# Starting credits on the expert loop's `expert_mm` and `added` semaphores, with the waits of all engines renumbered

A Trainium2 kernel in raw Bass, reviewed for correctness before it was run.

## The reference

~~~python
import jax, jax.numpy as jnp
from jax import lax
import numpy as np
D_MODEL = 1024
BATCH = 1
SEQ = 256
DEPTH = 2
N_MEM = 256
N_EVEN = (DEPTH + 1) // 2
N_ODD = DEPTH // 2
EPS = 1e-6
ROPE_THETA = 10000.0
GLA_HEADS = 4
GLA_DK = D_MODEL // 16
GLA_DV = D_MODEL // 8
GLA_GATE_RANK = 16
GLA_TAU = 16.0
GLA_CHUNK = 64
SB_HEADS = 8
SB_DH = D_MODEL // 16
SB_Q_BLOCK = 128
MOBA_HEADS = 8
MOBA_DH = D_MODEL // 16
MOBA_BLOCK = 256
MOBA_TOPK = 3
MOBA_Q_BLOCK = 64
RG_WIDTH = D_MODEL // 2
RG_BLOCKS = 8
RG_BDIM = RG_WIDTH // RG_BLOCKS
RG_CONV = 4
RG_C = 8.0
XA_HEADS = 4
XA_DH = D_MODEL // 8
PEER_HEADS = 8
PEER_NKEYS = 128
PEER_N = PEER_NKEYS * PEER_NKEYS
PEER_DQ = D_MODEL // 4
PEER_TOPK = 16
PEER_T_BLOCK = 128
EVEN_WIDTHS = (GLA_HEADS * GLA_DK, GLA_HEADS * GLA_DK, GLA_HEADS * GLA_DV, GLA_HEADS * GLA_DV,
               GLA_GATE_RANK, SB_HEADS * SB_DH, SB_HEADS * SB_DH, SB_HEADS * SB_DH)
EVEN_IN = sum(EVEN_WIDTHS)
EVEN_OUT = GLA_HEADS * GLA_DV + SB_HEADS * SB_DH
ODD_WIDTHS = (MOBA_HEADS * MOBA_DH, MOBA_HEADS * MOBA_DH, MOBA_HEADS * MOBA_DH, RG_WIDTH, RG_WIDTH)
ODD_IN = sum(ODD_WIDTHS)
ODD_OUT = MOBA_HEADS * MOBA_DH + RG_WIDTH
kernel_name = "hybrid_gla_sb_moba_rglru_peer"
def _split(z, widths):
    offs, acc = [], 0
    for w in widths[:-1]:
        acc += w
        offs.append(acc)
    return jnp.split(z, offs, axis=-1)
def rmsnorm(x, g):
    xf = x.astype(jnp.float32)
    y = xf * lax.rsqrt(jnp.mean(xf * xf, axis=-1, keepdims=True) + EPS)
    return (y * g.astype(jnp.float32)).astype(x.dtype)
def rope_tables(positions, dh):
    inv_freq = ROPE_THETA ** (-jnp.arange(0, dh, 2, dtype=jnp.float32) / dh)
    ang = positions.astype(jnp.float32)[..., None] * inv_freq
    return jnp.cos(ang)[:, :, None, :], jnp.sin(ang)[:, :, None, :]
def apply_rope(t, cos, sin):
    tf = t.astype(jnp.float32)
    t1, t2 = jnp.split(tf, 2, axis=-1)
    return jnp.concatenate([t1 * cos - t2 * sin, t2 * cos + t1 * sin], axis=-1).astype(t.dtype)
def gla_attention(q, k, v, log_a):
    B, S, H, DK = q.shape
    DV = v.shape[-1]
    C = GLA_CHUNK
    NC = S // C
    def to_chunks(t):
        return t.reshape(B, NC, C, H, t.shape[-1]).transpose(1, 0, 3, 2, 4)
    qc, kc, vc, gc = to_chunks(q * (DK ** -0.5)), to_chunks(k), to_chunks(v), to_chunks(log_a)
    causal = jnp.tril(jnp.ones((C, C), dtype=bool))[:, :, None]
    def step(state, inp):
        qi, ki, vi, gi = inp
        b = jnp.cumsum(gi.astype(jnp.float32), axis=-2)
        o_inter = jnp.einsum('bhtk,bhkv->bhtv', qi * jnp.exp(b), state)
        diff = b[:, :, :, None, :] - b[:, :, None, :, :]
        decay = jnp.exp(jnp.where(causal, diff, -jnp.inf))
        scores = jnp.einsum('bhtk,bhsk,bhtsk->bhts', qi, ki, decay)
        o_intra = jnp.einsum('bhts,bhsv->bhtv', scores, vi)
        b_last = b[:, :, -1:, :]
        k_dec = ki * jnp.exp(b_last - b)
        state = state * jnp.exp(b_last[:, :, 0, :, None]) + jnp.einsum('bhsk,bhsv->bhkv', k_dec, vi)
        return state, o_inter + o_intra
    state0 = jnp.zeros((B, H, DK, DV), jnp.float32)
    _, out = lax.scan(step, state0, (qc, kc, vc, gc))
    return out.transpose(1, 0, 3, 2, 4).reshape(B, S, H, DV).astype(v.dtype)
def stick_breaking_attention(q, k, v):
    B, S, H, D = q.shape
    NQ = S // SB_Q_BLOCK
    qb = q.reshape(B, NQ, SB_Q_BLOCK, H, D).transpose(1, 0, 3, 2, 4)
    kt = k.transpose(0, 2, 1, 3)
    vt = v.transpose(0, 2, 1, 3)
    kpos = jnp.arange(S)
    def block(args):
        qi, i = args
        qpos = i * SB_Q_BLOCK + jnp.arange(SB_Q_BLOCK)
        past = kpos[None, :] < qpos[:, None]
        z = jnp.einsum('bhqd,bhsd->bhqs', qi, kt).astype(jnp.float32) * (D ** -0.5)
        log_beta = jax.nn.log_sigmoid(z)
        log_rem = jnp.where(past, -jax.nn.softplus(z), 0.0)
        after = lax.cumsum(log_rem, axis=3, reverse=True) - log_rem
        w = jnp.where(past, jnp.exp(log_beta + after), 0.0)
        return jnp.einsum('bhqs,bhsd->bhqd', w.astype(vt.dtype), vt)
    out = lax.map(block, (qb, jnp.arange(NQ)))
    return out.transpose(1, 0, 3, 2, 4).reshape(B, S, H * D)
def moba_attention(q, k, v):
    B, S, H, D = q.shape
    NB = -(-S // MOBA_BLOCK)
    S_pad = NB * MOBA_BLOCK
    K_EFF = min(MOBA_TOPK, NB)
    pad = ((0, 0), (0, S_pad - S), (0, 0), (0, 0))
    kp = jnp.pad(k, pad).transpose(0, 2, 1, 3).reshape(B, H, NB, MOBA_BLOCK, D)
    vp = jnp.pad(v, pad).transpose(0, 2, 1, 3).reshape(B, H, NB, MOBA_BLOCK, D)
    k_mean = jnp.mean(kp.astype(jnp.float32), axis=3)
    NQ = S // MOBA_Q_BLOCK
    qb = q.reshape(B, NQ, MOBA_Q_BLOCK, H, D).transpose(1, 0, 3, 2, 4)
    scale = D ** -0.5
    bi = jnp.arange(B)[:, None, None, None]
    hi = jnp.arange(H)[None, :, None, None]
    def block(args):
        qi, i = args
        qpos = i * MOBA_Q_BLOCK + jnp.arange(MOBA_Q_BLOCK)
        own = (i * MOBA_Q_BLOCK) // MOBA_BLOCK
        gate = jnp.einsum('bhqd,bhnd->bhqn', qi.astype(jnp.float32), k_mean)
        gate = jnp.where(jnp.arange(NB)[None, :] < own, gate, -jnp.inf)
        _, sel = lax.top_k(gate, K_EFF)
        valid = jnp.arange(K_EFF) < own
        kg = kp[bi, hi, sel]
        vg = vp[bi, hi, sel]
        s_sel = jnp.einsum('bhqd,bhqnsd->bhqns', qi, kg).astype(jnp.float32) * scale
        s_sel = jnp.where(valid[:, None], s_sel, -jnp.inf)
        k_own = lax.dynamic_index_in_dim(kp, own, axis=2, keepdims=False)
        v_own = lax.dynamic_index_in_dim(vp, own, axis=2, keepdims=False)
        s_own = jnp.einsum('bhqd,bhsd->bhqs', qi, k_own).astype(jnp.float32) * scale
        own_pos = own * MOBA_BLOCK + jnp.arange(MOBA_BLOCK)
        s_own = jnp.where(own_pos[None, :] <= qpos[:, None], s_own, -jnp.inf)
        Qb = qi.shape[2]
        logits = jnp.concatenate([s_sel.reshape(B, H, Qb, K_EFF * MOBA_BLOCK), s_own], axis=-1)
        p = jax.nn.softmax(logits, axis=-1).astype(v.dtype)
        p_sel = p[..., :K_EFF * MOBA_BLOCK].reshape(B, H, Qb, K_EFF, MOBA_BLOCK)
        p_own = p[..., K_EFF * MOBA_BLOCK:]
        return (jnp.einsum('bhqns,bhqnsd->bhqd', p_sel, vg)
                + jnp.einsum('bhqs,bhsd->bhqd', p_own, v_own))
    out = lax.map(block, (qb, jnp.arange(NQ)))
    return out.transpose(1, 0, 3, 2, 4).reshape(B, S, H * D)
def rg_lru(xb, conv_w, conv_b, wa, ba, wx, bx, lam):
    B, S, W = xb.shape
    xc = lax.conv_general_dilated(xb, conv_w[:, None, :].astype(xb.dtype), window_strides=(1,),
                                  padding=[(RG_CONV - 1, 0)],
                                  dimension_numbers=('NWC', 'WIO', 'NWC'),
                                  feature_group_count=W) + conv_b
    xf = xc.astype(jnp.float32)
    xg = xf.reshape(B, S, RG_BLOCKS, RG_BDIM)
    r = jax.nn.sigmoid(jnp.einsum('bsgi,gij->bsgj', xg, wa.astype(jnp.float32)).reshape(B, S, W) + ba)
    ig = jax.nn.sigmoid(jnp.einsum('bsgi,gij->bsgj', xg, wx.astype(jnp.float32)).reshape(B, S, W) + bx)
    log_a = -RG_C * r * jax.nn.softplus(-lam.astype(jnp.float32))
    a = jnp.exp(log_a)
    u = jnp.sqrt(-jnp.expm1(2.0 * log_a)) * (ig * xf)
    def combine(left, right):
        a1, b1 = left
        a2, b2 = right
        return a1 * a2, a2 * b1 + b2
    _, h = lax.associative_scan(combine, (a, u), axis=1)
    return h.astype(xb.dtype)
def even_mixer(h, w_in, gate_up, gate_b, gla_out_norm, w_out):
    B, S, _ = h.shape
    gq, gk, gv, gr, gg, sq, sk, sv = _split(h @ w_in, EVEN_WIDTHS)
    log_a = jax.nn.log_sigmoid((gg @ gate_up + gate_b).astype(jnp.float32)) / GLA_TAU
    a_out = gla_attention(gq.reshape(B, S, GLA_HEADS, GLA_DK), gk.reshape(B, S, GLA_HEADS, GLA_DK),
                          gv.reshape(B, S, GLA_HEADS, GLA_DV), log_a.reshape(B, S, GLA_HEADS, GLA_DK))
    a_out = rmsnorm(a_out, gla_out_norm).reshape(B, S, GLA_HEADS * GLA_DV) * jax.nn.silu(gr)
    shp = (B, S, SB_HEADS, SB_DH)
    b_out = stick_breaking_attention(sq.reshape(shp), sk.reshape(shp), sv.reshape(shp))
    return jnp.concatenate([a_out, b_out], axis=-1) @ w_out
def odd_mixer(h, cos, sin, w_in, q_norm, k_norm, conv_w, conv_b, wa, ba, wx, bx, lam, w_out):
    B, S, _ = h.shape
    mq, mk, mv, rx, rg = _split(h @ w_in, ODD_WIDTHS)
    shp = (B, S, MOBA_HEADS, MOBA_DH)
    q = apply_rope(rmsnorm(mq.reshape(shp), q_norm), cos, sin)
    k = apply_rope(rmsnorm(mk.reshape(shp), k_norm), cos, sin)
    c_out = moba_attention(q, k, mv.reshape(shp))
    d_out = rg_lru(rx, conv_w, conv_b, wa, ba, wx, bx, lam) * jax.nn.gelu(rg)
    return jnp.concatenate([c_out, d_out], axis=-1) @ w_out
def memory_cross_attention(xn, memn, wq, wkv, q_norm, k_norm, wo):
    B, S, _ = xn.shape
    M = memn.shape[1]
    q = rmsnorm((xn @ wq).reshape(B, S, XA_HEADS, XA_DH), q_norm)
    k, v = jnp.split(memn @ wkv, 2, axis=-1)
    k = rmsnorm(k.reshape(B, M, XA_HEADS, XA_DH), k_norm)
    v = v.reshape(B, M, XA_HEADS, XA_DH)
    s = jnp.einsum('bshd,bmhd->bhsm', q, k).astype(jnp.float32) * (XA_DH ** -0.5)
    p = jax.nn.softmax(s, axis=-1).astype(v.dtype)
    o = jnp.einsum('bhsm,bmhd->bshd', p, v).reshape(B, S, XA_HEADS * XA_DH)
    return o @ wo
def peer_ffn(xn, wq, subkeys, u, v):
    B, S, D = xn.shape
    T = B * S
    NT = T // PEER_T_BLOCK
    K = PEER_TOPK
    def block(xi):
        Tb = xi.shape[0]
        q = (xi @ wq).reshape(Tb, PEER_HEADS, 2, PEER_DQ // 2)
        s = jnp.einsum('thcd,hcnd->thcn', q, subkeys).astype(jnp.float32)
        s1, i1 = lax.top_k(s[:, :, 0], K)
        s2, i2 = lax.top_k(s[:, :, 1], K)
        cand = (s1[..., :, None] + s2[..., None, :]).reshape(Tb, PEER_HEADS, K * K)
        cidx = (i1[..., :, None] * PEER_NKEYS + i2[..., None, :]).reshape(Tb, PEER_HEADS, K * K)
        top_s, pos = lax.top_k(cand, K)
        eidx = jnp.take_along_axis(cidx, pos, axis=-1)
        g = jax.nn.softmax(top_s, axis=-1)
        ue = u[eidx]
        ve = v[eidx]
        act = jax.nn.gelu(jnp.einsum('td,thkd->thk', xi, ue).astype(jnp.float32), approximate=False)
        return jnp.einsum('thk,thkd->td', (g * act).astype(ve.dtype), ve)
    out = lax.map(block, xn.reshape(NT, PEER_T_BLOCK, D))
    return out.reshape(B, S, D)
def setup_inputs(seed: int = 0) -> dict:
    key = jax.random.key(seed)
    ks = iter(jax.random.split(key, 48))
    f32 = jnp.float32
    def nrm(shape, scale):
        return jax.random.normal(next(ks), shape, f32) * scale
    def gain(shape):
        return 1.0 + 0.02 * jax.random.normal(next(ks), shape, f32)
    x = jax.random.normal(next(ks), (BATCH, SEQ, D_MODEL), f32)
    mem = jax.random.normal(next(ks), (BATCH, N_MEM, D_MODEL), f32)
    offs = jax.random.randint(next(ks), (BATCH, 1), 0, 4096, dtype=jnp.int32)
    positions = offs + jnp.arange(SEQ, dtype=jnp.int32)[None, :]
    a_target = jax.random.uniform(next(ks), (N_ODD, RG_WIDTH), f32, minval=0.9, maxval=0.999)
    s_lam = a_target ** (1.0 / RG_C)
    lam = jnp.log(s_lam) - jnp.log1p(-s_lam)
    return {
        "x": x,
        "mem": mem,
        "positions": positions,
        "ev_norm": gain((N_EVEN, D_MODEL)),
        "ev_w_in": nrm((N_EVEN, D_MODEL, EVEN_IN), D_MODEL ** -0.5),
        "ev_gla_gate_up": nrm((N_EVEN, GLA_GATE_RANK, GLA_HEADS * GLA_DK), GLA_GATE_RANK ** -0.5),
        "ev_gla_gate_b": nrm((N_EVEN, GLA_HEADS * GLA_DK), 0.1),
        "ev_gla_out_norm": gain((N_EVEN, GLA_DV)),
        "ev_w_out": nrm((N_EVEN, EVEN_OUT, D_MODEL), EVEN_OUT ** -0.5),
        "od_norm": gain((N_ODD, D_MODEL)),
        "od_w_in": nrm((N_ODD, D_MODEL, ODD_IN), D_MODEL ** -0.5),
        "od_q_norm": gain((N_ODD, MOBA_DH)),
        "od_k_norm": gain((N_ODD, MOBA_DH)),
        "od_conv_w": nrm((N_ODD, RG_CONV, RG_WIDTH), RG_CONV ** -0.5),
        "od_conv_b": nrm((N_ODD, RG_WIDTH), 0.02),
        "od_gate_a_w": nrm((N_ODD, RG_BLOCKS, RG_BDIM, RG_BDIM), RG_BDIM ** -0.5),
        "od_gate_a_b": nrm((N_ODD, RG_WIDTH), 0.02),
        "od_gate_x_w": nrm((N_ODD, RG_BLOCKS, RG_BDIM, RG_BDIM), RG_BDIM ** -0.5),
        "od_gate_x_b": nrm((N_ODD, RG_WIDTH), 0.02),
        "od_lambda": lam,
        "od_w_out": nrm((N_ODD, ODD_OUT, D_MODEL), ODD_OUT ** -0.5),
        "xa_norm": gain((DEPTH, D_MODEL)),
        "xa_mem_norm": gain((DEPTH, D_MODEL)),
        "xa_wq": nrm((DEPTH, D_MODEL, XA_HEADS * XA_DH), D_MODEL ** -0.5),
        "xa_wkv": nrm((DEPTH, D_MODEL, 2 * XA_HEADS * XA_DH), D_MODEL ** -0.5),
        "xa_q_norm": gain((DEPTH, XA_DH)),
        "xa_k_norm": gain((DEPTH, XA_DH)),
        "xa_wo": nrm((DEPTH, XA_HEADS * XA_DH, D_MODEL), (XA_HEADS * XA_DH) ** -0.5),
        "ffn_norm": gain((DEPTH, D_MODEL)),
        "peer_wq": nrm((DEPTH, D_MODEL, PEER_HEADS * PEER_DQ), D_MODEL ** -0.5),
        "peer_subkeys": nrm((DEPTH, PEER_HEADS, 2, PEER_NKEYS, PEER_DQ // 2), (PEER_DQ // 2) ** -0.5),
        "peer_u": nrm((DEPTH, PEER_N, D_MODEL), D_MODEL ** -0.5),
        "peer_v": nrm((DEPTH, PEER_N, D_MODEL), PEER_HEADS ** -0.5),
    }
def reference(x, mem, positions,
              ev_norm, ev_w_in, ev_gla_gate_up, ev_gla_gate_b, ev_gla_out_norm, ev_w_out,
              od_norm, od_w_in, od_q_norm, od_k_norm, od_conv_w, od_conv_b,
              od_gate_a_w, od_gate_a_b, od_gate_x_w, od_gate_x_b, od_lambda, od_w_out,
              xa_norm, xa_mem_norm, xa_wq, xa_wkv, xa_q_norm, xa_k_norm, xa_wo,
              ffn_norm, peer_wq, peer_subkeys, peer_u, peer_v):
    cos, sin = rope_tables(positions, MOBA_DH)
    for l in range(DEPTH):
        if l % 2 == 0:
            e = l // 2
            x = x + even_mixer(rmsnorm(x, ev_norm[e]), ev_w_in[e], ev_gla_gate_up[e], ev_gla_gate_b[e],
                               ev_gla_out_norm[e], ev_w_out[e])
        else:
            o = l // 2
            x = x + odd_mixer(rmsnorm(x, od_norm[o]), cos, sin, od_w_in[o], od_q_norm[o], od_k_norm[o],
                              od_conv_w[o], od_conv_b[o], od_gate_a_w[o], od_gate_a_b[o],
                              od_gate_x_w[o], od_gate_x_b[o], od_lambda[o], od_w_out[o])
        x = x + memory_cross_attention(rmsnorm(x, xa_norm[l]), rmsnorm(mem, xa_mem_norm[l]),
                                       xa_wq[l], xa_wkv[l], xa_q_norm[l], xa_k_norm[l], xa_wo[l])
        x = x + peer_ffn(rmsnorm(x, ffn_norm[l]), peer_wq[l], peer_subkeys[l], peer_u[l], peer_v[l])
    return x
_drawn_inputs = setup_inputs
def setup_inputs(seed=0):
    import zlib
    import numpy as np
    out = dict(_drawn_inputs(seed))
    spreads = {}
    factors = {'od_norm': 3.729,
     'od_q_norm': 8.0,
     'od_k_norm': 8.0,
     'od_gate_a_b': 8.0,
     'od_gate_x_b': 8.0,
     'xa_norm': 4.266,
     'xa_mem_norm': 3.403,
     'xa_q_norm': 4.454,
     'xa_k_norm': 4.22}
    for name, (base, spread) in spreads.items():
        noise = np.random.default_rng([zlib.crc32(name.encode()), seed]).standard_normal(out[name].shape)
        drawn = base * np.exp(spread * noise) if base else spread * noise
        out[name] = __import__('jax').numpy.asarray(drawn.astype(out[name].dtype))
    for name, factor in factors.items():
        out[name] = (out[name] * factor).astype(out[name].dtype)
    return out
~~~

## The kernel before

This version passed the check below.

Parts that the change does not touch are left out, as marked.

~~~python
import math
from contextlib import ExitStack
import concourse.bass as bass
import numpy as np
from concourse import mybir
D = 1024
T = 256
M = 256
P = 128
KC = D // P
TT = T // P
LAYERS = 2
BANKS = 8
BANK = 512
EPS = 1e-6
GLA_H, GLA_DK, GLA_DV, GLA_RANK, GLA_TAU = 4, 64, 128, 16, 16.0
GLA_CHUNK = 64
SB_H, SB_D = 8, 64
MO_H, MO_D = 8, 64
RG_W, RG_CONV, RG_C = 512, 4, 8.0
RG_B = 64
XA_H, XA_D = 4, 128
PE_H, PE_K, PE_KEYS, PE_DQ = 8, 16, 128, 128
EXPERTS = PE_KEYS * PE_KEYS
PAIRS = PE_H * PE_K
EV = dict(gq=0, gk=256, gv=512, gr=1024, gg=1536, sq=1552, sk=2064, sv=2576)
OD = dict(mq=0, mk=512, mv=1024, rx=1536, rg=2048)
RING = 4
BLOCK = 4096
VECS = {}
# ... lines 31 to 37 left out
NVEC = sum(n for _, n in VECS.values())
LEVELS = [P >> i for i in range(8)]
CONSTS = {}
# ... lines 41 to 44 left out
NCONST = sum(n for _, n in CONSTS.values())
G = 8
TURNS = T // G
# ... lines 48 to 142 left out
def trunk(nc, d, out_d):
    F, I32, U32 = mybir.dt.float32, mybir.dt.int32, mybir.dt.uint32
    ACT, ALU, AX = mybir.ActivationFunctionType, mybir.AluOpType, mybir.AxisListType
    X = AX.X
    JOB = psum_jobs()
    BLOCKS = weight_blocks(d)
    AT = {name: b for b, (name, _, _) in enumerate(BLOCKS)}
    with ExitStack() as ctx:
        def sb(name, shape, dt=F):
            return ctx.enter_context(nc.sbuf_tensor(name, shape, dt))
        def sem(name):
            return ctx.enter_context(nc.semaphore(name))
# ... lines 155 to 256 left out
        psum = ctx.enter_context(nc.psum_tensor("psum", [P, BANKS, BANK], F))
# ... lines 258 to 306 left out
        weighed = sem("weighed")
        expert_mm = sem("expert_mm")
        added = sem("added")
        stored = sem("stored")
        block = ctx.enter_context(nc.Block())
        def full(eng, name):
            n = JOB[name]
            eng.wait_ge(psum_full[n % BANKS], n // BANKS + 1)
            return psum[:, n % BANKS, :]
        def bank_free(name):
            return psum_free[JOB[name] % BANKS]
        def copied(eng, *names):
            for name in names:
                n = JOB[name]
                eng.wait_ge(psum_free[n % BANKS], n // BANKS + 1)
        def parts(name, n):
            return [f"{name}{i}" for i in range(n)]
        def pairs(ap, n=T):
            return ap[:, 0:2 * n].rearrange("p (a t) -> p a t", t=n)
        NORM = {n: i + 1 for i, n in enumerate(["ev", "mem", "xa0", "ffn0", "od", "xa1", "ffn1"])}
        H = {n: i + 1 for i, n in enumerate(["ev", "xa0", "ffn0", "od", "xa1", "ffn1"])}
        HEAD = {"x0": 0, "m": XA_H, "x1": XA_H + MO_H}
        @block.sync
        def _(sp):
            sp.dma_start(xT[:], d["xT"]).then_inc(in_x, 16)
            sp.dma_start(cst[:], d["consts"]).then_inc(in_small, 16)
            sp.dma_start(vecs[:], d["vecs"]).then_inc(in_small, 16)
            sp.dma_start(w_gg[:], d["ev_w_in"][:, EV["gg"]:EV["gg"] + GLA_RANK]
                         .rearrange("(k p) n -> p k n", p=P)).then_inc(in_small, 16)
            sp.dma_start(gate_up[:], d["gate_up"]).then_inc(in_small, 16)
            def load(b):
                _, src, _ = BLOCKS[b]
                if b >= RING:
                    full(sp, BLOCKS[b - RING][2])
                dst = ring[:, b % RING, :]
                if len(src.shape) == 3:
                    dst = dst.rearrange("p (k n) -> p k n", n=src.shape[2])
                else:
                    dst = dst[:, 0:src.shape[1]]
                sp.dma_start(dst, src).then_inc(w_loaded[b % RING], 16)
            load(0)
            sp.dma_start(memT[:], d["memT"]).then_inc(in_mem, 16)
            for b in range(1, RING):
                load(b)
            sp.dma_start(w_rg[:], d["rg_gates"]).then_inc(in_mem, 16)
            sp.dma_start(sinT[:].bitcast(I32), d["positions"].to_broadcast([P, T])).then_inc(in_mem, 16)
            for b in range(RING, len(BLOCKS)):
                load(b)
            sp.wait_ge(added, LAYERS * TURNS)
            sp.dma_start(out_d, xT[:]).then_inc(stored, 16)
            sp.wait_ge(stored, 16)
        @block.tensor
        def _(pe):
            seen = [0]
            def job(name):
                n = JOB[name]
                assert n == seen[0], (name, n, seen[0])
                seen[0] += 1
                if n >= BANKS:
                    pe.wait_ge(psum_free[n % BANKS], n // BANKS)
                return psum[:, n % BANKS, :], psum_full[n % BANKS]
            def weights(name, shape3=None):
                b = AT[name]
                pe.wait_ge(w_loaded[b % RING], 16 * (b // RING + 1))
                n = shape3 or 512
                return ring[:, b % RING, :].rearrange("p (k n) -> p k n", n=n)
            def mm(out, lhsT, rhs, start=True, stop=True):
                return nc.tensor.matmul(out, lhsT, rhs, start=start, stop=stop)
            def features(name, w, col, rhs, nk=KC):
                o, done = job(name)
                for j in range(2):
                    for k in range(nk):
                        last = mm(o[:, j * T:(j + 1) * T], w[:, k, col + j * P:col + (j + 1) * P],
                                  rhs[:, k, :], k == 0, k == nk - 1)
                last.then_inc(done, 1)
                return last
            def rows(name, w, lhs, tile):
                o, done = job(name)
                for k in range(KC):
                    last = mm(o, lhs[:, k, tile * P:(tile + 1) * P], w[:, k, :], k == 0, k == KC - 1)
                last.then_inc(done, 1)
            def norm(name):
                pe.wait_ge(summed, NORM[name])
                o, done = job(f"norm_{name}")
                mm(o[:, 0:T], ones, red[:]).then_inc(done, 1)
            def memory(l):
                pe.wait_ge(mem_ready, l + 1)
                w = weights(f"xk{l}")
                for i in range(2):
                    features(f"xk{l}.{i}", w, 2 * P * i, mh)
# ... lines 397 to 449 left out
                    features(f"xo{l}.{i}", w, 2 * P * i, oT, XA_H)
            def project_out(kind):
                for b in range(2):
                    w = weights(f"{kind}_out{b}")
                    for i in range(2):
                        features(f"{kind}_out{2 * b + i}", w, 2 * P * i, mixT)
            def peer(l):
                norm(f"ffn{l}")
                pe.wait_ge(h_ready, H[f"ffn{l}"])
                for b in range(4):
                    w = weights(f"pq{l}{b}")
                    for i in range(2):
                        features(f"pq{l}.{2 * b + i}", w, 2 * P * i, hT)
                b = AT[f"sub{l}"]
                pe.wait_ge(w_loaded[b % RING], 16 * (b // RING + 1))
                sub = ring[:, b % RING, 0:16 * PE_KEYS].rearrange("p (c n) -> p c n", n=PE_KEYS)
                copied(pe, *parts(f"pq{l}.", 8))
                for t in range(TT):
                    for g in range(4):
                        o, done = job(f"ps{l}.{4 * t + g}")
                        for c in range(4):
                            last = mm(o[:, c * P:(c + 1) * P], qpT[:, 4 * g + c, t * P:(t + 1) * P],
                                      sub[:, 4 * g + c, :])
                        last.then_inc(done, 1)
                pe.wait_ge(routed, l + 1)
                o, done = job(f"pt{l}")
                for t in range(TT):
                    nc.tensor.transpose(o[:, t * P:(t + 1) * P], eidx[:, t, :], ident)
                    last = nc.tensor.transpose(o[:, T + t * P:T + (t + 1) * P], gates[:, t, :], ident)
                last.then_inc(done, 1)
                copied(pe, f"pt{l}")
                at, turn_at = l * T, l * TURNS
                def spread_x(i, j):
                    if j >= 2:
                        pe.wait_ge(dotted, G * i + (at + j - 1))
                    for c in range(KC):
                        last = nc.tensor.transpose(xb[j % 2][:, c * P:(c + 1) * P],
                                                   x_turn[:, c, j:j + 1].to_broadcast([P, P]), ident)
                    last.then_inc(spread, 1)
                with pe.Fori(0, TURNS) as i:
                    pe.wait_ge(turn_in, 2 * i + (2 * turn_at + 2))
                    pe.wait_ge(added, i + turn_at)
                    spread_x(i, 0)
                    for j in range(G):
                        if j + 1 < G:
                            spread_x(i, j + 1)
                        pe.wait_ge(weighed, G * i + (at + j + 1))
                        for c in range(KC):
                            last = mm(po[:, c, j:j + 1], slot[j][:, D + c * P:D + (c + 1) * P], wts[:, j:j + 1])
                        last.then_inc(expert_mm, 1)
            pe.wait_ge(in_small, 64)
            norm("ev")
            norm("mem")
            pe.wait_ge(h_ready, H["ev"])
            w = weights("ev_qk")
            features("gq", w, 0, hT)
            features("gk", w, 256, hT)
            o, done = job("gg")
            for k in range(KC):
                last = mm(o[0:GLA_RANK, 0:T], w_gg[:, k, :], hT[:, k, :], k == 0, k == KC - 1)
            last.then_inc(done, 1)
            copied(pe, "gg")
            o, done = job("gate")
            for a in range(2):
                last = mm(o[:, a * T:(a + 1) * T], gate_up[:, a * P:(a + 1) * P], ggT[0:GLA_RANK, :])
            last.then_inc(done, 1)
            w = weights("ev_gv")
            rows("gv0", w, hT, 0)
            rows("gv1", w, hT, 1)
            for n in ("sq", "sk"):
                w = weights(f"ev_{n}")
                features(f"{n}0", w, 0, hT)
                features(f"{n}1", w, 256, hT)
            w = weights("ev_sv")
            rows("sv0", w, hT, 0)
            rows("sv1", w, hT, 1)
            w = weights("ev_gr")
            features("gr0", w, 0, hT)
            features("gr1", w, 256, hT)
            for li in range(len(LEVELS) + 1):
                if li == 0:
                    copied(pe, "gq", "gk")
                if li < len(LEVELS):
                    pe.wait_ge(level_in, li + 1)
                    q_, k_ = qs[:, li % 2], ks[:, li % 2]
                else:
                    q_, k_ = gqk[:, 0:2], gqk[:, 2:4]
                for par in range(2):
                    r = slice(64 * par, 64 * par + 64)
                    o, done = job(f"lev{li}.{par}")
                    for a in range(2):
                        if li == 0:
# ... lines 542 to 659 left out
        def _(act):
# ... lines 661 to 699 left out
                    copied(act, f"{kind}n{l}.{i}")
                    fn(r, r, ACT.Exp, scale=-0.5).then_inc(k_rstd, 1)
            def memory(l):
                project([f"xk{l}.0", f"xk{l}.1"], [knT[:, 0:2, :], knT[:, 2:4, :]])
                head_norms(l, "xk", knT)
                project([f"xv{l}.0", f"xv{l}.1"], [vM[:, 0, :], vM[:, 1, :]])
            def cross(l):
                copied(act, *parts("ev_out" if l == 0 else "od_out", 4))
                square(f"xa{l}", xT[:].rearrange("p c t -> p (c t)"))
                norm(f"xa{l}")
                project([f"xq{l}.0", f"xq{l}.1"], [xqT[:, 0:2, :], xqT[:, 2:4, :]])
                head_norms(l, "xq", xqT)
                at = HEAD[f"x{l}"]
                def probs_of(h):
                    act.wait_ge(neg_max, at + h + 1)
                    o = full(act, f"xs{l}.{h}")
                    for q in range(TT):
                        ins = fn(xp[:, h % 2, q, :], o[:, q * M:(q + 1) * M], ACT.Exp, scale=XA_D ** -0.5,
                                 bias=small[:, 4 * (h % 2) + q:4 * (h % 2) + q + 1],
                                 accum_out=small[:, 4 * (h % 2) + 2 + q:4 * (h % 2) + 3 + q])
                        if q == 0:
                            link(ins)
                    ins.then_inc(bank_free(f"xs{l}.{h}"), 1)
                for h in range(XA_H + 2):
                    if h < XA_H:
                        probs_of(h)
                    if 0 <= h - 1 < XA_H:
                        copy_out(f"xt{l}.{h - 1}", xpt[:, (h - 1) % 2])
                    if h - 2 >= 0:
                        copy_out(f"xm{l}.{h - 2}", oT[:, h - 2, :])
            def peer(l):
                copied(act, *parts(f"xo{l}.", 4))
                square(f"ffn{l}", xT[:].rearrange("p c t -> p (c t)"))
                norm(f"ffn{l}")
                project([f"pq{l}.{i}" for i in range(8)], [qpT[:, 2 * i:2 * i + 2, :] for i in range(8)])
                for t in range(TT):
                    act.wait_ge(top_ready, TT * l + t + 1)
                    fn(top, top, ACT.Exp).then_inc(top_exp, 1)
                copied(act, f"pt{l}")
                at, turn_at = l * T, l * TURNS
                with act.Fori(0, TURNS) as i:
                    act.wait_ge(expert_mm, G * i + at)
                    nc.scalar.activation(gate_turn[:], gateT[:, bass.ds(i * G, G)], ACT.Copy).then_inc(turn_in, 1)
                    nc.scalar.activation(x_turn[:], hT[:, :, bass.ds(i * G, G)], ACT.Copy).then_inc(turn_in, 1)
                    act.wait_ge(turn_in, 2 * i + (2 * turn_at + 2))
                    for j in range(G):
                        act.wait_ge(dotted, G * i + (at + j + 1))
                        nc.scalar.activation(gelus[:, j:j + 1], dots[:, j:j + 1], ACT.Gelu).then_inc(gelu_done, 1)
                        act.wait_ge(gelu_done, G * i + (at + j + 1))
                        nc.scalar.activation(wts[:, j:j + 1], gelus[:, j:j + 1], ACT.Copy,
                                             scale=gate_turn[:, j:j + 1]).then_inc(weighed, 1)
            act.wait_ge(in_x, 16)
            square("ev", xT[:].rearrange("p c t -> p (c t)"))
            act.wait_ge(in_mem, 48)
            square("mem", memT[:].rearrange("p c t -> p (c t)"))
            norm("ev")
            act.wait_ge(h_ready, 1)
            norm("mem")
            project(["gq", "gk"], [gqk[:, 0:2, :], gqk[:, 2:4, :]], [GLA_DK ** -0.5, 1.0])
            copy_out("gg", ggT[0:GLA_RANK, :])
            copied(act, "gate")
            link(fn(gl, gy, ACT.Abs))
            link(fn(gl, gl, ACT.Exp, scale=-1.0))
            fn(gl, gl, ACT.Ln, bias=1.0).then_inc(gate_log, 1)
            project(["gv0", "gv1"], [gv[:, 0, :], gv[:, 1, :]])
            project(["sq0", "sq1"], [sqk[:, 0:2, :], sqk[:, 2:4, :]], [SB_D ** -0.5] * 2)
            for li, m in enumerate(LEVELS):
                act.wait_ge(dist_ready, li + 1)
                e = dec[:, li].rearrange("p a (n m) -> p (a n) m", m=2 * m)
                fn(e[:, :, m:], e[:, :, m:], ACT.Exp, scale=1.0 / GLA_TAU).then_inc(decay_ready, 1)
                fn(e[:, :, :m], e[:, :, :m], ACT.Exp, scale=-1.0 / GLA_TAU).then_inc(decay_ready, 1)
            project(["sk0", "sk1"], [sqk[:, 4:6, :], sqk[:, 6:8, :]])
            project(["sv0", "sv1"], [sv[:, 0, :], sv[:, 1, :]])
            project(["gr0", "gr1"], [grT[:, 0:2, :], grT[:, 2:4, :]])
            act.wait_ge(tables, 1)
            fn(sinT[:], sinT[:], ACT.Sin).then_inc(tables, 1)
            fn(cosT[:], cosT[:], ACT.Sin).then_inc(tables, 1)
            act.wait_ge(scores_in, 1)
            for i in range(2):
                o = full(act, f"glao{i}")
                link(fn(go[:, 2 * i:2 * i + 2, :], pairs(o), ACT.Copy))
                fn(sqb[:, i * 512:(i + 1) * 512], o, ACT.Square).then_inc(bank_free(f"glao{i}"), 1)
            link(fn(gden, grT, ACT.Exp, scale=-1.0))
            for i in range(2):
                o = full(act, f"glan{i}")
                r = sqb[:, 1024 + i * 512:1024 + (i + 1) * 512]
                fn(r, o, ACT.Ln, scale=1.0 / GLA_DV, bias=EPS).then_inc(bank_free(f"glan{i}"), 1)
                copied(act, f"glan{i}")
                fn(r, r, ACT.Exp, scale=-0.5).then_inc(gla_gate, 1)
            def sb_soften(h):
                o = full(act, f"sbz{h}")[:, 0:3 * P]
                if h >= 3:
                    act.wait_ge(sb_rem, h - 2)
                a = sb_abs[:, h % 3, :]
                link(fn(a, o, ACT.Abs))
                link(fn(a, a, ACT.Exp, scale=-1.0))
                fn(a, a, ACT.Ln, bias=1.0).then_inc(sb_soft, 1)
            def sb_weigh(h):
                o = full(act, f"sbr{h}")[:, 0:3 * P]
                if h >= 3 and (h - 3) % 2 == 0:
                    act.wait_ge(sb_mixed, (h - 3) // 2 + 1)
                fn(sb_w[:, h % 3, :], o, ACT.Exp).then_inc(bank_free(f"sbr{h}"), 1)
            for h in range(SB_H + 2):
                if h < SB_H:
                    sb_soften(h)
                if 0 <= h - 1 < SB_H:
                    sb_weigh(h - 1)
                if h - 2 >= 0 and (h - 2) % 2:
                    copy_out(f"sbo{(h - 2) // 2}", mixT[:, 4 + (h - 2) // 2, :])
            act.wait_ge(gla_out, 1)
            memory(0)
            cross(0)
            peer(0)
            l1 = small[:, 16:20]
            link(fn(l1, vec("lam"), ACT.Abs))
            link(fn(l1, l1, ACT.Exp, scale=-1.0))
            fn(l1, l1, ACT.Ln, bias=1.0).then_inc(lam_a, 1)
            act.wait_ge(added, TURNS)
            square("od", xT[:].rearrange("p c t -> p (c t)"))
            norm("od")
            act.wait_ge(summed, NORM["od"])
            for i in range(4):
                copy_out(f"mqk{i}", mqk[:, 2 * i:2 * i + 2, :])
                copied(act, f"mqk{i}")
                fn(sqb[:, i * 512:(i + 1) * 512], mqk[:, 2 * i:2 * i + 2, :].rearrange("p a t -> p (a t)"),
                   ACT.Square).then_inc(mo_sq, 1)
            for i in range(4):
                o = full(act, f"mqkn{i}")
                r = sqb[:, i * 512:(i + 1) * 512]
                fn(r, o, ACT.Ln, scale=1.0 / MO_D, bias=EPS).then_inc(bank_free(f"mqkn{i}"), 1)
                copied(act, f"mqkn{i}")
                fn(r, r, ACT.Exp, scale=-0.5).then_inc(mo_rstd, 1)
            project(["mv0", "mv1", "rx0", "rx1", "rg0", "rg1"],
                    [mv[:, 0, :], mv[:, 1, :], rxT[:, 0:2, :], rxT[:, 2:4, :], rgT[:, 0:2, :], rgT[:, 2:4, :]])
            act.wait_ge(lam_b, 1)
            for c in range(4):
                o = full(act, f"rgate{c}")
                for j in range(2):
                    ins = fn(gax[:, c, j, :], o[:, j * T:(j + 1) * T], ACT.Exp, scale=-1.0,
                             bias=small[:, 24 + 4 * j + c:25 + 4 * j + c])
                    if j == 0:
                        link(ins)
                ins.then_inc(bank_free(f"rgate{c}"), 1)
            def mo_probs(h):
                act.wait_ge(neg_max, HEAD["m"] + h + 1)
                s = ms_sb[:, h % 2, :]
                b = 4 * (h % 2)
                link(fn(mp[:, h % 2, 0:P], s[:, 0:P], ACT.Exp, scale=MO_D ** -0.5, bias=small[:, b:b + 1],
                        accum_out=small[:, b + 2:b + 3]))
                fn(mp[:, h % 2, P:3 * P], s[:, P:3 * P], ACT.Exp, scale=MO_D ** -0.5,
                   bias=small[:, b + 1:b + 2], accum_out=small[:, b + 3:b + 4]).then_inc(probs, 1)
            def mo_flipped(h):
                if h >= 2 and h % 2 == 0:
                    act.wait_ge(mo_mixed, h // 2)
                copy_out(f"mt{h}", mpt[:, h % 2, :])
            for h in range(MO_H + 2):
                if h < MO_H:
                    mo_probs(h)
                if 0 <= h - 1 < MO_H:
# ... lines 859 to 871 left out
        def _(dve):
            V = nc.vector
# ... lines 874 to 940 left out
            def peer(l):
                norm(f"ffn{l}", xT, vec(f"ffn_norm{l}"), hT, h_ready)
                NEG = -3.0e38
# ... lines 944 to 988 left out
                    settle()
                    step(V.tensor_copy(paf[:, 0], pa))
                    settle()
                    step(V.tensor_single_scalar(pa, pos, PE_K - 1, op=ALU.bitwise_and))
                    settle()
                    step(V.tensor_copy(paf[:, 1], pa))
                    settle()
                    iota = const("iota").rearrange("p (o k) -> p o k", o=1).to_broadcast([P, PE_K, PE_K])
                    i2 = i16f[:, t].rearrange("p (h c) k -> p h c k", c=2)
                    for c in range(2):
                        for h in range(PE_H):
                            step(V.tensor_tensor(hot[:, h], paf[:, c, h].rearrange("p (k o) -> p k o", o=1).to_broadcast([P, PE_K, PE_K]),
                                                 iota, ALU.is_equal))
                        settle()
                        for h in range(PE_H):
                            step(V.tensor_tensor(hot[:, h], hot[:, h], i2[:, h, c, :].rearrange("p (o k) -> p o k", o=1)
                                                 .to_broadcast([P, PE_K, PE_K]), ALU.mult))
                        settle()
                        link(V.tensor_reduce(sel[:, c], hot, X, ALU.add))
                    e_ = eidx[:, t].rearrange("p (h k) -> p h k", k=PE_K)
                    link(V.scalar_tensor_tensor(e_, sel[:, 0], float(PE_KEYS), sel[:, 1], ALU.mult, ALU.add))
                    link(V.tensor_scalar(e_, e_, float(l * EXPERTS), None, ALU.add))
                    dve.wait_ge(top_exp, TT * l + t + 1)
                    link(V.tensor_reduce(small[:, 48:56], top, X, ALU.add))
                    link(V.reciprocal(small[:, 56:64], small[:, 48:56]))
                    ins = V.tensor_tensor(gates[:, t].rearrange("p (h k) -> p h k", k=PE_K), top,
                                          small[:, 56:64].rearrange("p (h o) -> p h o", o=1).to_broadcast([P, PE_H, PE_K]), ALU.mult)
                    if t < TT - 1:
                        link(ins)
                ins.then_inc(routed, 1)
                o = full(dve, f"pt{l}")
                step(V.tensor_copy(idxT[:], o[:, 0:T]))
                V.tensor_copy(gateT[:], o[:, T:2 * T]).then_inc(bank_free(f"pt{l}"), 1)
                at, turn_at = l * T, l * TURNS
                with dve.Fori(0, TURNS) as i:
                    for j in range(G):
                        dve.wait_ge(gathered[j], 16 * i + 16 * (turn_at + 1))
                        dve.wait_ge(spread, G * i + (at + j + 1))
                        V.tensor_tensor_reduce(out=junk, in0=slot[j][:, 0:D], in1=xb[j % 2], scale=1.0, scalar=0.0,
                                               op0=ALU.mult, op1=ALU.add, accum_out=dots[:, j:j + 1]).then_inc(dotted, 1)
                        dve.wait_ge(dotted, G * i + (at + j + 1))
                    dve.wait_ge(expert_mm, G * i + (at + G))
                    xs = xT[:, :, bass.ds(i * G, G)]
                    V.tensor_tensor(xs, xs, po, ALU.add).then_inc(added, 1)
                dve.wait_ge(added, (l + 1) * TURNS)
            dve.wait_ge(in_small, 64)
            dve.wait_ge(in_x, 16)
            step(V.memset(qs, 0.0))
            step(V.memset(ks, 0.0))
            step(V.memset(attn, 0.0))
            norm("ev", xT, vec("ev_norm"), hT, h_ready)
            dve.wait_ge(in_mem, 48)
            norm("mem", memT[:], None, memT[:], None)
            ang, kk = cosT[:], red[:]
            tmp = rstd[:]
            link(V.tensor_copy(ang, sinT[:].bitcast(I32)))
            link(V.tensor_scalar(ang, ang, const("inv_freq"), None, ALU.mult))
            link(V.tensor_scalar(kk, ang, 1.0 / (2 * math.pi), 12582912.0, ALU.mult, ALU.add))
            link(V.tensor_scalar(kk, kk, 12582912.0, None, ALU.subtract))
            c1 = 6.28125
            c2 = float(np.float32(np.floor((2 * math.pi - c1) * 2 ** 21) / 2 ** 21))
            c3 = 2 * math.pi - c1 - c2
            for c_ in (c1, c2, c3):
                link(V.scalar_tensor_tensor(ang, kk, -c_, ang, ALU.mult, ALU.add))
            link(V.tensor_scalar(sinT[:], ang, 3.1415925, -3.1415925, ALU.min, ALU.max))
            link(V.tensor_scalar(ang, ang, math.pi / 2, None, ALU.add))
            link(V.tensor_scalar(tmp, ang, math.pi, None, ALU.is_gt))
            link(V.scalar_tensor_tensor(ang, tmp, -2 * math.pi, ang, ALU.mult, ALU.add))
            V.tensor_scalar(ang, ang, 3.1415925, -3.1415925, ALU.min, ALU.max).then_inc(tables, 1)
            o = full(dve, "gate")
            step(V.tensor_scalar(gy[:, 0, :], o[:, 0:T], vec("gate_b")[:, 0:1], None, ALU.add))
            V.tensor_scalar(gy[:, 1, :], o[:, T:2 * T], vec("gate_b")[:, 1:2], None, ALU.add)\
                .then_inc(bank_free("gate"), 1)
            dve.wait_ge(gate_log, 1)
            link(V.scalar_tensor_tensor(gl, gy, 0.0, gl, ALU.min, ALU.subtract))
            for a in range(2):
                step(V.tensor_tensor_scan(gy[:, a, :], ones_row, gl[:, a, :], 0.0, ALU.mult, ALU.add))
            settle()
            for li, m in enumerate(LEVELS):
                b_ = gy.rearrange("p a (n m) -> p (a n) m", m=2 * m)
                e = dec[:, li].rearrange("p a (n m) -> p (a n) m", m=2 * m)
                V.tensor_tensor(e, b_, b_[:, :, m - 1:m].to_broadcast([P, T // m, 2 * m]), ALU.subtract).then_inc(dist_ready, 1)
            def level_operands(li, m):
                dve.wait_ge(decay_ready, 2 * li + 2)
                dve.wait_ge(dist_ready, len(LEVELS))
                if li == 0:
# ... lines 1075 to 1105 left out
            level_scores(len(LEVELS))
            dve.sem_inc(scores_in, 1)
            def sb_remain(h):
                o = full(dve, f"sbz{h}")[:, 0:3 * P]
# ... lines 1110 to 1179 left out
            for c in range(4):
                link(V.tensor_scalar(la[:, c, :], gax[:, c, 0, :], small[:, 20 + c:21 + c], None, ALU.mult))
            dve.sem_inc(decay_log, 1)
            dve.wait_ge(conv_ready, 4)
            link(V.tensor_tensor(xcT, xcT, gax[:, :, 1, :], ALU.mult))
# ... lines 1185 to 1201 left out
                if h < MO_H:
                    mo_max(h)
                if h >= 1:
                    mo_div(h - 1)
            dve.wait_ge(decay_act, 1)
            link(V.tensor_scalar(rden, th, -1.0, 1.0, ALU.mult, ALU.add))
            link(V.reciprocal(rden, rden))
            link(V.scalar_tensor_tensor(th, th, -2.0, rden, ALU.mult, ALU.mult))
            dve.sem_inc(root_in, 1)
            dve.wait_ge(root_out, 1)
            link(V.tensor_tensor(xcT, xcT, th, ALU.mult))
            for c in range(4):
                step(V.tensor_tensor_scan(rden[:, c, :], ra[:, c, :], xcT[:, c, :], 0.0, ALU.mult, ALU.add))
            settle()
            dve.wait_ge(rg_gelu, 1)
            V.tensor_tensor(mixT[:, 4:8, :], rden, rgT, ALU.mult).then_inc(mix_dve, 1)
            copied(dve, *parts("mm", 4))
            memory(1)
            head_norm(1, "xk", knT)
            residual([f"od_out{i}" for i in range(4)])
            cross(1)
            peer(1)
        @block.gpsimd
        def _(pool):
            def take(j):
                nc.gpsimd.indirect_dma_start(slot[j], None, d["experts"],
                                             bass.IndirectOffsetOnAxis(ap=idx_turn[:, j:j + 1], axis=0))\
                    .then_inc(gathered[j], 16)
            for l in range(LAYERS):
                at, turn_at = l * T, l * TURNS
                copied(pool, f"pt{l}")
                nc.gpsimd.tensor_copy(idx_turn[:], idxT[:, 0:G]).then_inc(turn_idx, 1)
                pool.wait_ge(turn_idx, turn_at + 1)
                for j in range(G):
                    take(j)
                with pool.Fori(1, TURNS) as i:
                    for j in range(G):
                        pool.wait_ge(gathered[j], 16 * i + 16 * turn_at)
                    nc.gpsimd.tensor_copy(idx_turn[:], idxT[:, bass.ds(i * G, G)]).then_inc(turn_idx, 1)
                    pool.wait_ge(turn_idx, i + (turn_at + 1))
                    for j in range(G):
                        pool.wait_ge(expert_mm, G * i + (at + j + 1 - G))
                        pool.sem_inc(slot_taken, 1)
                        take(j)
def kernel(**inputs):
    from concourse import bacc
    from concourse.bass_utils import run_bass_kernel_spmd
    a = {k: np.asarray(v) for k, v in inputs.items()}
    def columns(v, n=P):
        return np.ascontiguousarray(v.reshape(-1, n).T)
    def transposed(x):
        return np.ascontiguousarray(x.T.reshape(-1, P, x.shape[0]).transpose(1, 0, 2))
    vecs = np.zeros((P, NVEC), np.float32)
    def put(name, v):
        at, n = VECS[name]
        vecs[:, at:at + n] = v
    put("ev_norm", columns(a["ev_norm"][0]))
    put("od_norm", columns(a["od_norm"][0]))
    for l in range(LAYERS):
        put(f"xa_norm{l}", columns(a["xa_norm"][l]))
        put(f"xa_mem_norm{l}", columns(a["xa_mem_norm"][l]))
        put(f"ffn_norm{l}", columns(a["ffn_norm"][l]))
        put(f"xa_q_norm{l}", columns(a["xa_q_norm"][l]))
        put(f"xa_k_norm{l}", columns(a["xa_k_norm"][l]))
    put("gate_b", columns(a["ev_gla_gate_b"][0]))
    put("gla_out_norm", columns(a["ev_gla_out_norm"][0]))
    put("mo_q_norm", columns(np.concatenate([a["od_q_norm"][0]] * 2)))
    put("mo_k_norm", columns(np.concatenate([a["od_k_norm"][0]] * 2)))
    cw = a["od_conv_w"][0].reshape(RG_CONV, 4, P)
    put("conv_w", cw.transpose(2, 1, 0).reshape(P, 4 * RG_CONV))
    put("conv_b", columns(a["od_conv_b"][0]))
    put("gate_a_b", columns(a["od_gate_a_b"][0]))
    put("gate_x_b", columns(a["od_gate_x_b"][0]))
    put("lam", columns(a["od_lambda"][0]))
    rg = np.zeros((P, 2, 4, P), np.float32)
    for i, name in enumerate(("od_gate_a_w", "od_gate_x_w")):
        for b in range(8):
            r = slice(64 * (b % 2), 64 * (b % 2) + 64)
            rg[r, i, b // 2, r] = a[name][0, b]
    sub = a["peer_subkeys"].reshape(LAYERS, 16, PE_KEYS, PE_DQ).transpose(0, 3, 1, 2)
    arrays = {
        "xT": transposed(a["x"][0]), "memT": transposed(a["mem"][0]),
        "positions": np.ascontiguousarray(a["positions"]),
# ... lines 1285 to 1287 left out
        "od_w_in": np.ascontiguousarray(a["od_w_in"][0]), "od_w_out": np.ascontiguousarray(a["od_w_out"][0]),
        "subkeys": np.ascontiguousarray(sub).reshape(LAYERS, PE_DQ, 16 * PE_KEYS),
        "experts": np.concatenate([a["peer_u"].reshape(-1, D), a["peer_v"].reshape(-1, D)], 1),
    }
    for l in range(LAYERS):
        for name in ("xa_wq", "xa_wkv", "xa_wo", "peer_wq"):
            arrays[f"{name}{l}"] = np.ascontiguousarray(a[name][l])
    nc = bacc.Bacc("TRN2", target_bir_lowering=False, num_devices=1)
    d = {n: nc.dram_tensor(f"in_{n}", x.shape, mybir.dt.from_np(x.dtype), kind="ExternalInput").ap()
         for n, x in arrays.items()}
    out_d = nc.dram_tensor("out_0", (P, KC, T), mybir.dt.float32, kind="ExternalOutput").ap()
# ... lines 1299 to 1303 left out
~~~

## The change

The PEER expert loop passes each turn of eight tokens round four engines, and its first trip used to wait for `expert_mm` and `added` to reach zero. The change gives each semaphore one starting credit, from `pe.sem_inc(expert_mm, 1)` and `dve.sem_inc(added, 1)` at the head of the engine that owns the later increments. Every wait on the two semaphores is raised by one. The first trip then waits for a real increment, and all later waits keep their meaning.

~~~diff
--- before.py
+++ after.py
@@ -351,9 +351,9 @@
             sp.dma_start(w_rg[:], d["rg_gates"]).then_inc(in_mem, 16)
             sp.dma_start(sinT[:].bitcast(I32), d["positions"].to_broadcast([P, T])).then_inc(in_mem, 16)
             for b in range(RING, len(BLOCKS)):
                 load(b)
-            sp.wait_ge(added, LAYERS * TURNS)
+            sp.wait_ge(added, LAYERS * TURNS + 1)
             sp.dma_start(out_d, xT[:]).then_inc(stored, 16)
             sp.wait_ge(stored, 16)
         @block.tensor
         def _(pe):
@@ -487,17 +487,18 @@
                                                    x_turn[:, c, j:j + 1].to_broadcast([P, P]), ident)
                     last.then_inc(spread, 1)
                 with pe.Fori(0, TURNS) as i:
                     pe.wait_ge(turn_in, 2 * i + (2 * turn_at + 2))
-                    pe.wait_ge(added, i + turn_at)
+                    pe.wait_ge(added, i + (turn_at + 1))
                     spread_x(i, 0)
                     for j in range(G):
                         if j + 1 < G:
                             spread_x(i, j + 1)
                         pe.wait_ge(weighed, G * i + (at + j + 1))
                         for c in range(KC):
                             last = mm(po[:, c, j:j + 1], slot[j][:, D + c * P:D + (c + 1) * P], wts[:, j:j + 1])
                         last.then_inc(expert_mm, 1)
+            pe.sem_inc(expert_mm, 1)
             pe.wait_ge(in_small, 64)
             norm("ev")
             norm("mem")
             pe.wait_ge(h_ready, H["ev"])
@@ -737,9 +738,9 @@
                     fn(top, top, ACT.Exp).then_inc(top_exp, 1)
                 copied(act, f"pt{l}")
                 at, turn_at = l * T, l * TURNS
                 with act.Fori(0, TURNS) as i:
-                    act.wait_ge(expert_mm, G * i + at)
+                    act.wait_ge(expert_mm, G * i + (at + 1))
                     nc.scalar.activation(gate_turn[:], gateT[:, bass.ds(i * G, G)], ACT.Copy).then_inc(turn_in, 1)
                     nc.scalar.activation(x_turn[:], hT[:, :, bass.ds(i * G, G)], ACT.Copy).then_inc(turn_in, 1)
                     act.wait_ge(turn_in, 2 * i + (2 * turn_at + 2))
                     for j in range(G):
@@ -813,9 +814,9 @@
             l1 = small[:, 16:20]
             link(fn(l1, vec("lam"), ACT.Abs))
             link(fn(l1, l1, ACT.Exp, scale=-1.0))
             fn(l1, l1, ACT.Ln, bias=1.0).then_inc(lam_a, 1)
-            act.wait_ge(added, TURNS)
+            act.wait_ge(added, TURNS + 1)
             square("od", xT[:].rearrange("p c t -> p (c t)"))
             norm("od")
             act.wait_ge(summed, NORM["od"])
             for i in range(4):
@@ -1026,12 +1027,13 @@
                         dve.wait_ge(spread, G * i + (at + j + 1))
                         V.tensor_tensor_reduce(out=junk, in0=slot[j][:, 0:D], in1=xb[j % 2], scale=1.0, scalar=0.0,
                                                op0=ALU.mult, op1=ALU.add, accum_out=dots[:, j:j + 1]).then_inc(dotted, 1)
                         dve.wait_ge(dotted, G * i + (at + j + 1))
-                    dve.wait_ge(expert_mm, G * i + (at + G))
+                    dve.wait_ge(expert_mm, G * i + (at + G + 1))
                     xs = xT[:, :, bass.ds(i * G, G)]
                     V.tensor_tensor(xs, xs, po, ALU.add).then_inc(added, 1)
-                dve.wait_ge(added, (l + 1) * TURNS)
+                dve.wait_ge(added, (l + 1) * TURNS + 1)
+            dve.sem_inc(added, 1)
             dve.wait_ge(in_small, 64)
             dve.wait_ge(in_x, 16)
             step(V.memset(qs, 0.0))
             step(V.memset(ks, 0.0))
@@ -1239,9 +1241,9 @@
                         pool.wait_ge(gathered[j], 16 * i + 16 * turn_at)
                     nc.gpsimd.tensor_copy(idx_turn[:], idxT[:, bass.ds(i * G, G)]).then_inc(turn_idx, 1)
                     pool.wait_ge(turn_idx, i + (turn_at + 1))
                     for j in range(G):
-                        pool.wait_ge(expert_mm, G * i + (at + j + 1 - G))
+                        pool.wait_ge(expert_mm, G * i + (at + j + 2 - G))
                         pool.sem_inc(slot_taken, 1)
                         take(j)
 def kernel(**inputs):
     from concourse import bacc
~~~

## The check

The check is the build for the chip, then a run in the instruction-level simulator with its race detector on. The run must end, and the outputs must be finite and agree with the reference within bounds. The ways it can end:

A. it passes
B. a data race: two accesses to the same memory (SBUF, PSUM or DRAM) that nothing orders, a PSUM bank conflict among them
C. a semaphore race: a wait that different increments can meet, or an increment or clear that is not ordered with a wait and can change what the wait sees
D. deadlock or hang: instructions wait on each other for ever, whether the build finds the cycle, the simulator stops, or the run times out
E. NaN or inf turns up in an output or on the way
F. wrong values: finite, but they differ from the reference by more than the check allows
G. a read of memory that was never written or still holds another tile's data, or an access out of bounds
H. the build refuses the kernel: no space, an operand or instruction that the hardware rules do not allow, or a check of the builder such as low-precision accumulation
I. the chip stops the program with an error

## The review, before the run

**Increments and owners.** Only PE raises `expert_mm`: one `sem_inc`, then one per token from `last.then_inc(expert_mm, 1)`. The total is 1 + 2·256 = 513. Only VectorE raises `added`: one `sem_inc`, then one per turn, so 1 + 2·32 = 65. Both `sem_inc` lines stand at function level, after `def peer` and ahead of each engine's first waits. They run once, not once per layer.

**Waits on `expert_mm`**, with `at` = 0 or 256:
- ScalarE, `G * i + (at + 1)`. Trip 0 of layer 0 needs 1, the credit alone. Layer 1 trip 0 needs 257, all of layer 0. The greatest is 505. It guards `x_turn` and `gate_turn` against the previous turn. Right.
- VectorE, `G * i + (at + G + 1)`. The first needs 9, the last 248 + 256 + 9 = 513. Reachable and exact, so `po` is complete before it is added.
- GpSimd, `G * i + (at + j + 2 - G)`, with `i` from 1. For i=1, j=0, at=0 it needs 2: the credit and token 0. The last is 248 + 256 + 7 + 2 − 8 = 505: the credit and 504 tokens, so slot 7 of the turn before has been read. A stale `+ 1` here would refill a slot one token early; it has been changed.

**Waits on `added`**, with `turn_at` = 0 or 32:
- PE, `i + (turn_at + 1)`. Trip 0 needs 1; layer 1 trip 31 needs 64, every turn before it. This protects `po` and the first two `spread_x` writes, which have no `dotted` wait for `j < 2`.
- ScalarE, `TURNS + 1` = 33 before squaring `xT` for "od". Right.
- VectorE, `(l + 1) * TURNS + 1` = 33 and 65. Right.
- Sync, `LAYERS * TURNS + 1` = 65 before the output DMA. It equals the final total, so it neither hangs nor starts early.

**Deadlock.** The first trip now truly waits for increments. Neither `sem_inc` has a wait before it. PE gives its credit before `pe.wait_ge(in_small, 64)`, and VectorE does the same. ScalarE then fills `x_turn`, PE spreads it, and the former cycle runs.

**Semaphore race.** The credit could be confused with a later increment if the two were unordered. ScalarE must see `expert_mm >= 1` before it raises `turn_in`. PE waits on `turn_in`, and also on `weighed`, before the first counted matmul. PE must see `added >= 1` before the spread that VectorE needs for its dot products and its first add. Each credit is therefore ordered before the next increment by a chain of waits, as well as by program order.

The Trainium skill's page "PSUM — Partial Sum Buffer" warns that an increment on a sequencer nop does not show that earlier engine work has completed. These two credits stand for no earlier work, so nothing depends on that.

**Buffers in flight.** `slot[j]`, `xb`, `po`, `x_turn`, `gate_turn` and `idx_turn` keep the same ordering edges, since each threshold and its count move by one together. The waits on `gathered`, `spread`, `dotted`, `weighed`, `turn_in` and `turn_idx` use other semaphores and need no change. PE's first job after layer 0 that is visible in the dependencies is "od" norm; it waits for `summed`, behind ScalarE's `added` wait.

**Build and numerics.** `sem_inc` is already used on VectorE and GpSimd. No operand, shape, dtype or arithmetic changes, and no new read appears.

**Least trust.** The parts left out deserve it: an unraised wait there on `added` or `expert_mm` would pass one turn or one token early. The visible consumers of `xT`, `po` and the slots already account for every wait the design needs.

A 0.93, B 0.02, C 0.02, D 0.01, E 0.003, F 0.007, G 0.003, H 0.005, I 0.002.

Forecast: A.

## The result

The version passed the check.

## Which parts matter

Each of these was run through the same check:

- the change without its part at lines 355 to 355 (from `sp.wait_ge(added, LAYERS * TURNS)`) of the kernel before: failed with a data race ("RaceCondition: Single-core race (core 0) / WRITE(xT) without proper synchronization with prior op READ(xT) that updates stored to 16, but this WRITE only waited on stored >= 0. The prior op is SDMA packets on HWDGE queue of SP (qSPDynamicHW) engines 0,1,2,3,4,5,6,7,8,9,10,11,12,13,14,15 (#41 on engine 0). / Prior Instruction I-123 :  SP DMACopy wait:S[added]>=64 out=[dt.float32@out_0_set:[[2048, 128], [1, 2048]]] in=[dt.float32@xT_set:[[2048, 128], [1, 2048]]] queue=qSPDynamicHW mode=Copy oob_is_err=True cce_op=AluOpType.bypass single_packet=False ant_dg")
- the change without its part at lines 491 to 491 (from `pe.wait_ge(added, i + turn_at)`) of the kernel before: passed the check
- the change without its part at lines 1030 to 1243 (from `dve.wait_ge(expert_mm, G * i + (at + G))`) of the kernel before: deadlocked ("DeadlockException: Deadlock detected! / simulate(): machine quiescent with 41 timeline(s) still parked — deadlock: /   core 0 I-1042: parked on DeviceAcquire { device: Engine { engine: PE, component: WAIT_STAGE }, role: OTHER, parts: DeviceParts { mask: 65535, mode: 0 } }")

## Why

The version passes because every shown threshold moved up by one together with its semaphore's count, and each credit comes from the engine that makes all later increments.

**The totals.** `expert_mm` reaches 1 + 2·256 = 513 and `added` reaches 1 + 2·32 = 65. VectorE's last wait on `expert_mm` needs 248 + 256 + 9 = 513. Sync's wait on `added` needs 65. Both are met exactly, so neither hangs.

**The output store.** `sp.wait_ge(added, LAYERS * TURNS + 1)` holds the DMA until the last add has written `xT`. With the old 64, the credit stands in for one turn and the store may start after 63 adds. That run failed with a data race: `Prior Instruction I-123` is an SP DMACopy with `wait:S[added]>=64`, reading `xT` while a later write has no order against it. The raise is necessary.

**The credit on `added`.** The run without lines 1030 to 1243 deadlocked. That span drops four things at once: VectorE's raised wait on `expert_mm`, its raised wait on `added`, `dve.sem_inc(added, 1)`, and GpSimd's raised wait.

The missing credit explains the deadlock by reading. In code order, PE waits for `added` to reach 1 at trip 0 of layer 0, before `spread_x(i, 0)`. VectorE waits for `spread` to reach 1 before its first dot, and makes its first `added` increment only at the end of that turn. PE therefore waits for VectorE's add, and VectorE waits for PE's spread. The message names PE's wait stage but no semaphore, so this attribution comes from the code.

**PE's wait at the turn boundary.** Without its raise, `pe.wait_ge(added, i + turn_at)` asks for nothing at trip 0 of layer 0, and elsewhere for only i + `turn_at` − 1 adds besides the credit. That run passed. The shown code gives another order:
- For `po`, the first matmul of trip i waits on `weighed` at `G * i + (at + 1)`. ScalarE raises that only after `dotted` reaches the same number. VectorE's dot for it stands after the previous turn's add in VectorE's own code. For i = 1 in layer 0 it is the ninth dot, behind the first add.
- For `xb`, the first two spreads of a turn overwrite tiles last read by dots 6 and 7 of the turn before. PE has already waited on `weighed` for token 7 there, and that follows dot 7.

So in the simulator the raise of this wait is not needed to keep `po` and `xb` safe.

**VectorE and GpSimd waits on `expert_mm`.** At turn 0 VectorE needs 9, the credit and eight tokens. The old 8 would let it read `po` after seven matmul groups. GpSimd at i = 1, j = 0 needs 2, the credit and token 0. The old 1 would be met by the credit alone, and `take(0)` could refill slot 0 before its matmuls read it. These two slips were not run alone, and the joint run ended in the deadlock and reported neither.

**Credits and identity of increments.** In the shown code PE makes every `expert_mm` increment and VectorE every `added` increment. Neither `sem_inc` has a wait before it. ScalarE's first wait for 1 on `expert_mm` can be met only by the credit, since the first counted matmul needs `weighed`, which ScalarE raises later.

**What stays open.** Leaving out either `sem_inc` alone, either of ScalarE's two raised waits, or VectorE's final wait on `added` alone was not run. The check did not need the credits in the first place, since the earlier version passed without them.

## On a chip

The credits come from `sem_inc`, and the skill page "PSUM — Partial Sum Buffer" says that a sequencer increment does not show that earlier engine work is complete; here they stand for no earlier work, so by the code nothing rests on such completion. The variant with PE's old threshold leans on VectorE's own program order where the raised wait names the add, and no chip run shows whether that margin holds. Both counts also assume that the semaphores start at zero, which nothing shown tests on a chip.

## The review in hindsight

The forecast was right. What decided it was matching totals to last waits, 513 and 65, and checking that each `sem_inc` line stands before any wait of its engine. The run with Sync's old threshold shows that 64 is too early, and the passing run that 65 does not hang.

One claim was incomplete. Of PE's wait on `added` the review said: "This protects `po` and the first two `spread_x` writes, which have no `dotted` wait for `j < 2`." The run with that wait one lower passed. The review did not look for a second path, though `pe.wait_ge(weighed, G * i + (at + j + 1))` leads through `dotted` to a VectorE dot behind the add. In that run PE's first wait asked for 0, so the step that PE "must see `added >= 1`" was not needed there to keep the credit apart; the review also named program order, and in the shown code VectorE makes every increment of `added`. Neither point touched the forecast.

## What to carry to other kernels

When a semaphore gets a starting credit, list every wait on it on every engine and recompute the first and last threshold against the new total. A consumer left at the old number can start one step early, as the output store could with 64 of 65. Check also that the credit is given before any wait that depends on it, or the first trip can close a cycle. Before saying that one wait protects a buffer, look for a second chain that orders the same accesses; a wait left one too low can still pass, and that pass does not show the lower number to be safe on a chip.
